# Rebalancing of weight-split work between the Pool and Vector engines, with new placement of weight leads, convolution taps, score heads and matmul parts in both blocks

A Trainium2 kernel in raw Bass, reviewed for correctness before it was run.

## The reference

~~~python
import jax, jax.numpy as jnp
from jax import lax
import numpy as np
import math
D_MODEL = 1024
BATCH = 1
SEQ = 512
DEPTH = 1
ATTN_HEADS = 8
HEAD_DIM = 64
ATTN_WIDTH = ATTN_HEADS * HEAD_DIM
CONV_WIDTH = D_MODEL - ATTN_WIDTH
CONV_KERNEL = 31
D_FF = 2816
FFN_KERNEL = 3
BLOCK_Q = 128
IN_WIDTH = 3 * ATTN_WIDTH + 2 * CONV_WIDTH
EPS = 1e-6
def rms_norm(x, g):
    xf = x.astype(jnp.float32)
    y = xf * lax.rsqrt(jnp.mean(xf * xf, axis=-1, keepdims=True) + EPS)
    return (y * g.astype(jnp.float32)).astype(x.dtype)
def layer_norm(x, g, b):
    xf = x.astype(jnp.float32)
    mu = jnp.mean(xf, axis=-1, keepdims=True)
    xc = xf - mu
    var = jnp.mean(xc * xc, axis=-1, keepdims=True)
    y = xc * lax.rsqrt(var + EPS) * g.astype(jnp.float32) + b.astype(jnp.float32)
    return y.astype(x.dtype)
def causal_depthwise_conv(x, w, b):
    k_width, channels = w.shape
    y = lax.conv_general_dilated(
        x, w[:, None, :].astype(x.dtype),
        window_strides=(1,), padding=[(k_width - 1, 0)],
        dimension_numbers=("NWC", "WIO", "NWC"),
        feature_group_count=channels)
    return y + b.astype(x.dtype)
def stick_breaking_attention(q, k, v):
    seq = q.shape[1]
    scale = q.shape[-1] ** -0.5
    outs = []
    for start in range(0, seq, BLOCK_Q):
        end = min(start + BLOCK_Q, seq)
        qb = q[:, start:end].astype(jnp.float32)
        kb = k[:, :end].astype(jnp.float32)
        vb = v[:, :end].astype(jnp.float32)
        z = jnp.einsum("bqhd,bkhd->bhqk", qb, kb) * scale
        t_idx = start + jnp.arange(end - start)[:, None]
        s_idx = jnp.arange(end)[None, :]
        mask = s_idx < t_idx
        log_beta = jax.nn.log_sigmoid(z)
        log_one_minus = jnp.where(mask, jax.nn.log_sigmoid(-z), 0.0)
        tail = lax.cumsum(log_one_minus, axis=3, reverse=True) - log_one_minus
        weights = jnp.where(mask, jnp.exp(log_beta + tail), 0.0)
        outs.append(jnp.einsum("bhqk,bkhd->bqhd", weights, vb))
    return jnp.concatenate(outs, axis=1).astype(v.dtype)
def first_inputs(seed: int = 0) -> dict:
    key = jax.random.key(seed)
    ks = jax.random.split(key, 16)
    f32 = jnp.float32
    out_scale = (2.0 * DEPTH) ** -0.5
    def nrm(k, shape, s):
        return jax.random.normal(k, shape, f32) * s
    return {
        "x": jax.random.normal(ks[0], (BATCH, SEQ, D_MODEL), f32),
        "norm1_g": 1.0 + nrm(ks[1], (DEPTH, D_MODEL), 0.02),
        "w_in": nrm(ks[2], (DEPTH, D_MODEL, IN_WIDTH), D_MODEL ** -0.5),
        "q_norm_g": 1.0 + nrm(ks[3], (DEPTH, HEAD_DIM), 0.02),
        "k_norm_g": 1.0 + nrm(ks[4], (DEPTH, HEAD_DIM), 0.02),
        "conv_dw_w": nrm(ks[5], (DEPTH, CONV_KERNEL, CONV_WIDTH), CONV_KERNEL ** -0.5),
        "conv_dw_b": nrm(ks[6], (DEPTH, CONV_WIDTH), 0.01),
        "conv_ln_g": 1.0 + nrm(ks[7], (DEPTH, CONV_WIDTH), 0.02),
        "conv_ln_b": nrm(ks[8], (DEPTH, CONV_WIDTH), 0.01),
        "w_out": nrm(ks[9], (DEPTH, D_MODEL, D_MODEL), D_MODEL ** -0.5 * out_scale),
        "norm2_g": 1.0 + nrm(ks[10], (DEPTH, D_MODEL), 0.02),
        "w_up": nrm(ks[11], (DEPTH, D_MODEL, 2 * D_FF), D_MODEL ** -0.5),
        "ffn_dw_w": nrm(ks[12], (DEPTH, FFN_KERNEL, D_FF), FFN_KERNEL ** -0.5),
        "ffn_dw_b": nrm(ks[13], (DEPTH, D_FF), 0.01),
        "w_down": nrm(ks[14], (DEPTH, D_FF, D_MODEL), D_FF ** -0.5 * out_scale),
    }
def first_block(x, norm1_g, w_in, q_norm_g, k_norm_g, conv_dw_w, conv_dw_b,
              conv_ln_g, conv_ln_b, w_out, norm2_g, w_up, ffn_dw_w, ffn_dw_b,
              w_down):
    bsz, seq, _ = x.shape
    splits = [ATTN_WIDTH, 2 * ATTN_WIDTH, 3 * ATTN_WIDTH, 3 * ATTN_WIDTH + CONV_WIDTH]
    for layer in range(DEPTH):
        h = rms_norm(x, norm1_g[layer])
        proj = h @ w_in[layer]
        q, k, v, glu_a, glu_b = jnp.split(proj, splits, axis=-1)
        q = rms_norm(q.reshape(bsz, seq, ATTN_HEADS, HEAD_DIM), q_norm_g[layer])
        k = rms_norm(k.reshape(bsz, seq, ATTN_HEADS, HEAD_DIM), k_norm_g[layer])
        v = v.reshape(bsz, seq, ATTN_HEADS, HEAD_DIM)
        attn = stick_breaking_attention(q, k, v).reshape(bsz, seq, ATTN_WIDTH)
        c = glu_a * jax.nn.sigmoid(glu_b)
        c = causal_depthwise_conv(c, conv_dw_w[layer], conv_dw_b[layer])
        c = jax.nn.silu(layer_norm(c, conv_ln_g[layer], conv_ln_b[layer]))
        mixed = jnp.concatenate([attn, c], axis=-1) @ w_out[layer]
        x = x + mixed
        h = rms_norm(x, norm2_g[layer])
        gate, val = jnp.split(h @ w_up[layer], 2, axis=-1)
        gate = jax.nn.silu(causal_depthwise_conv(gate, ffn_dw_w[layer], ffn_dw_b[layer]))
        x = x + (gate * val) @ w_down[layer]
    return x
MIX_WIDTH = D_MODEL
HG_HEADS = 4
HG_DK = 128
HG_DV = 128
HG_KEY_WIDTH = HG_HEADS * HG_DK
HG_VAL_WIDTH = HG_HEADS * HG_DV
HG_CHUNK = 64
ATT_HEADS = 8
ATT_KV_HEADS = 2
ATT_GROUP = ATT_HEADS // ATT_KV_HEADS
ATT_HD = 64
ATT_Q_WIDTH = ATT_HEADS * ATT_HD
ATT_KV_WIDTH = ATT_KV_HEADS * ATT_HD
WINDOW = 128
ATT_BLOCK = 128
HG_COLS = 2 * HG_KEY_WIDTH + 2 * HG_VAL_WIDTH
ATT_COLS = ATT_Q_WIDTH + 2 * ATT_KV_WIDTH
IN_COLS = HG_COLS + ATT_COLS
CONV_W = 3
def rmsnorm(x, w, eps=EPS):
    xf = x.astype(jnp.float32)
    inv = lax.rsqrt(jnp.mean(xf * xf, axis=-1, keepdims=True) + eps)
    return (xf * inv * w.astype(jnp.float32)).astype(x.dtype)
def hgrn2_chunkwise(q, k, v, log_f):
    B, S, H, DK = q.shape
    DV = v.shape[-1]
    n = S // HG_CHUNK
    def to_chunks(a):
        return a.astype(jnp.float32).reshape(B, n, HG_CHUNK, H, a.shape[-1]).transpose(1, 0, 3, 2, 4)
    qc, kc, vc, gc = to_chunks(q), to_chunks(k), to_chunks(v), to_chunks(log_f)
    causal = jnp.tril(jnp.ones((HG_CHUNK, HG_CHUNK), dtype=bool))[:, :, None]
    def step(state, inp):
        qi, ki, vi, gi = inp
        b = jnp.cumsum(gi, axis=2)
        rel = b[:, :, :, None, :] - b[:, :, None, :, :]
        decay = jnp.exp(jnp.where(causal, rel, -jnp.inf))
        scores = jnp.einsum('bhtk,bhsk,bhtsk->bhts', qi, ki, decay)
        intra = jnp.einsum('bhts,bhsv->bhtv', scores, vi)
        inter = jnp.einsum('bhtk,bhkv->bhtv', qi * jnp.exp(b), state)
        b_last = b[:, :, -1:, :]
        new_state = state * jnp.exp(b_last)[:, :, 0, :, None] + jnp.einsum(
            'bhsk,bhsv->bhkv', ki * jnp.exp(b_last - b), vi)
        return new_state, intra + inter
    state0 = jnp.zeros((B, H, DK, DV), jnp.float32)
    _, out = lax.scan(step, state0, (qc, kc, vc, gc))
    return out.transpose(1, 0, 3, 2, 4).reshape(B, S, H, DV)
def sliding_window_attention_with_sinks(q, k, v, sinks):
    B, S = q.shape[0], q.shape[1]
    nb = S // ATT_BLOCK
    scale = 1.0 / math.sqrt(ATT_HD)
    qb = q.astype(jnp.float32).reshape(B, nb, ATT_BLOCK, ATT_KV_HEADS, ATT_GROUP, ATT_HD)
    def band_keys(a):
        ap = jnp.pad(a.astype(jnp.float32), ((0, 0), (ATT_BLOCK, 0), (0, 0), (0, 0)))
        ap = ap.reshape(B, nb + 1, ATT_BLOCK, ATT_KV_HEADS, ATT_HD)
        return jnp.concatenate([ap[:, :-1], ap[:, 1:]], axis=2)
    kb, vb = band_keys(k), band_keys(v)
    scores = jnp.einsum('bnqhgd,bnkhd->bnhgqk', qb, kb) * scale
    qi = jnp.arange(ATT_BLOCK)[:, None]
    kj = jnp.arange(2 * ATT_BLOCK)[None, :]
    dist = qi + ATT_BLOCK - kj
    band = (dist >= 0) & (dist < WINDOW)
    key_pos = jnp.arange(nb)[:, None] * ATT_BLOCK + jnp.arange(2 * ATT_BLOCK)[None, :] - ATT_BLOCK
    mask = band[None] & (key_pos >= 0)[:, None, :]
    scores = jnp.where(mask[None, :, None, None], scores, -jnp.inf)
    sink = sinks.astype(jnp.float32).reshape(ATT_KV_HEADS, ATT_GROUP)[None, None, :, :, None, None]
    m = jnp.maximum(jnp.max(scores, axis=-1, keepdims=True), sink)
    p = jnp.exp(scores - m)
    denom = jnp.sum(p, axis=-1, keepdims=True) + jnp.exp(sink - m)
    out = jnp.einsum('bnhgqk,bnkhd->bnqhgd', p / denom, vb)
    return out.reshape(B, S, ATT_HEADS * ATT_HD)
def causal_depthwise_conv_2(a, w, b):
    C = a.shape[-1]
    y = lax.conv_general_dilated(
        a, w[:, None, :].astype(a.dtype), window_strides=(1,), padding=[(CONV_W - 1, 0)],
        dimension_numbers=('NWC', 'WIO', 'NWC'), feature_group_count=C)
    return y + b.astype(a.dtype)
def second_inputs(seed: int = 0) -> dict:
    key = jax.random.key(seed)
    ks = jax.random.split(key, 16)
    f32 = jnp.float32
    nrm = lambda k, shape, s: jax.random.normal(k, shape, f32) * s
    return {
        "x": jax.random.normal(ks[0], (BATCH, SEQ, D_MODEL), f32),
        "norm_mix_w": 1.0 + nrm(ks[1], (DEPTH, D_MODEL), 0.02),
        "w_in": nrm(ks[2], (DEPTH, D_MODEL, IN_COLS), D_MODEL ** -0.5),
        "b_attn": nrm(ks[3], (DEPTH, ATT_COLS), 0.02),
        "lb_logits": nrm(ks[4], (DEPTH + 1, HG_KEY_WIDTH), 0.1),
        "hg_norm_w": 1.0 + nrm(ks[5], (DEPTH, HG_DV), 0.02),
        "sinks": nrm(ks[6], (DEPTH, ATT_HEADS), 0.5),
        "w_out": nrm(ks[7], (DEPTH, MIX_WIDTH, D_MODEL), MIX_WIDTH ** -0.5),
        "norm_ffn_w": 1.0 + nrm(ks[8], (DEPTH, D_MODEL), 0.02),
        "w_gate": nrm(ks[9], (DEPTH, D_MODEL, D_FF), D_MODEL ** -0.5),
        "w_up": nrm(ks[10], (DEPTH, D_MODEL, D_FF), D_MODEL ** -0.5),
        "conv_w": nrm(ks[11], (DEPTH, CONV_W, D_FF), CONV_W ** -0.5),
        "conv_b": nrm(ks[12], (DEPTH, D_FF), 0.02),
        "w_down": nrm(ks[13], (DEPTH, D_FF, D_MODEL), D_FF ** -0.5),
        "final_norm_w": 1.0 + nrm(ks[14], (D_MODEL,), 0.02),
    }
def second_block(x, norm_mix_w, w_in, b_attn, lb_logits, hg_norm_w, sinks, w_out,
              norm_ffn_w, w_gate, w_up, conv_w, conv_b, w_down, final_norm_w):
    B, S, _ = x.shape
    lb_all = jnp.cumsum(jax.nn.softmax(lb_logits.astype(jnp.float32), axis=0), axis=0)[:DEPTH]
    h = x
    for l in range(DEPTH):
        u = rmsnorm(h, norm_mix_w[l])
        proj = u @ w_in[l]
        hq, hf, hi, hg, att = jnp.split(
            proj, [HG_KEY_WIDTH, 2 * HG_KEY_WIDTH, 2 * HG_KEY_WIDTH + HG_VAL_WIDTH, HG_COLS], axis=-1)
        lb = lb_all[l]
        f = lb + (1.0 - lb) * jax.nn.sigmoid(hf.astype(jnp.float32))
        log_f = jnp.log(f).reshape(B, S, HG_HEADS, HG_DK)
        k_hg = (1.0 - f).reshape(B, S, HG_HEADS, HG_DK)
        q_hg = hq.astype(jnp.float32).reshape(B, S, HG_HEADS, HG_DK) * (HG_DK ** -0.5)
        v_hg = hi.reshape(B, S, HG_HEADS, HG_DV)
        o_hg = hgrn2_chunkwise(q_hg, k_hg, v_hg, log_f)
        o_hg = rmsnorm(o_hg, hg_norm_w[l]).reshape(B, S, HG_VAL_WIDTH)
        o_hg = (o_hg * jax.nn.silu(hg.astype(jnp.float32))).astype(h.dtype)
        att = att + b_attn[l]
        aq, ak, av = jnp.split(att, [ATT_Q_WIDTH, ATT_Q_WIDTH + ATT_KV_WIDTH], axis=-1)
        o_att = sliding_window_attention_with_sinks(
            aq.reshape(B, S, ATT_HEADS, ATT_HD),
            ak.reshape(B, S, ATT_KV_HEADS, ATT_HD),
            av.reshape(B, S, ATT_KV_HEADS, ATT_HD),
            sinks[l]).astype(h.dtype)
        mix = jnp.concatenate([o_hg, o_att], axis=-1)
        h = h + mix @ w_out[l]
        v = rmsnorm(h, norm_ffn_w[l])
        gate = causal_depthwise_conv_2(v @ w_gate[l], conv_w[l], conv_b[l])
        h = h + (jax.nn.silu(gate) * (v @ w_up[l])) @ w_down[l]
    return rmsnorm(h, final_norm_w)
def setup_inputs(seed=0):
    out = dict(first_inputs(seed))
    for name, value in second_inputs(seed + 1).items():
        if name != "x":
            out[name + "_2"] = value
    return out
def reference(
    x, norm1_g, w_in, q_norm_g, k_norm_g, conv_dw_w, conv_dw_b, conv_ln_g, conv_ln_b, w_out,
    norm2_g, w_up, ffn_dw_w, ffn_dw_b, w_down, norm_mix_w_2, w_in_2, b_attn_2, lb_logits_2,
    hg_norm_w_2, sinks_2, w_out_2, norm_ffn_w_2, w_gate_2, w_up_2, conv_w_2, conv_b_2, w_down_2,
    final_norm_w_2,
):
    x = first_block(
        x, norm1_g, w_in, q_norm_g, k_norm_g, conv_dw_w, conv_dw_b, conv_ln_g, conv_ln_b, w_out,
        norm2_g, w_up, ffn_dw_w, ffn_dw_b, w_down,
    )
    return second_block(
        x, norm_mix_w_2, w_in_2, b_attn_2, lb_logits_2, hg_norm_w_2, sinks_2, w_out_2,
        norm_ffn_w_2, w_gate_2, w_up_2, conv_w_2, conv_b_2, w_down_2, final_norm_w_2,
    )
_drawn_inputs = setup_inputs
def setup_inputs(seed=0):
    import zlib
    import numpy as np
    out = dict(_drawn_inputs(seed))
    spreads = {}
    factors = {'norm1_g': 3.983,
     'q_norm_g': 8.0,
     'k_norm_g': 8.0,
     'conv_dw_b': 4.268,
     'conv_ln_g': 5.813,
     'conv_ln_b': 8.0,
     'norm2_g': 4.181,
     'ffn_dw_b': 8.0,
     'norm_mix_w_2': 3.323,
     'b_attn_2': 47.008,
     'hg_norm_w_2': 18.988,
     'sinks_2': 64.0,
     'norm_ffn_w_2': 12.406,
     'conv_b_2': 17.893,
     'final_norm_w_2': 22.957}
    for name, (base, spread) in spreads.items():
        noise = np.random.default_rng([zlib.crc32(name.encode()), seed]).standard_normal(out[name].shape)
        drawn = base * np.exp(spread * noise) if base else spread * noise
        out[name] = __import__('jax').numpy.asarray(drawn.astype(out[name].dtype))
    for name, factor in factors.items():
        out[name] = (out[name] * factor).astype(out[name].dtype)
    return out
~~~

## The kernel before

This version passed the check below.

Parts that the change does not touch are left out, as marked.

~~~python
from contextlib import ExitStack
import concourse.bass as bass
from concourse import mybir
ALU = mybir.AluOpType
ACT = mybir.ActivationFunctionType
F32 = mybir.dt.float32
F32R = mybir.dt.float32r
I32 = mybir.dt.int32
AX = mybir.AxisListType
P = 128
SEQ = 512
TT = SEQ // P
DM = 1024
KD = DM // P
DFF = 2816
KF = DFF // P
NUP = KF // 2
EPS = 1e-6
CK = 31
CT = 4
PAD = CK - 1
NEG = -1e30
U_IN, U_OUT, U_UP, U_DOWN = 0, 20, 28, 72
TURN_BANK = (6, 7, 4, 5)
U_IN2, U_OUT2, U_UP2, U_DOWN2, U_END = 94, 116, 124, 168, 190
C_N1, C_N2, C_NM, C_NF = 0, 8, 16, 24
C_CB, C_LG, C_LB, C_LL, C_HG = 32, 36, 40, 44, 52
C_FB, C_FB2, C_QG, C_KG, C_BA = 53, 75, 97, 98, 99
PROWS = (105, 66, 66, 124)
NPROW = 18
OUT_BANK = (0, 1, 2, 3, 6, 7, 2, 3)
AH = 8
Q_TILE, K_TILE = (4, 5, 0, 1), (6, 7, 2, 3)
QK_TILE = {8: 4, 9: 5, 10: 6, 11: 7, 12: 0, 13: 1, 14: 2, 15: 3}
SCALED = (4, 6, 5, 7, 0, 2, 1, 3)
SCALE_BANK = (0, 1, 2, 3, 7, 6, 7, 6)
VALUE_BANK = (7, 6, 7, 6)
GC = 27
FILL = (1, 3, 5, 7, 12, 17, 22, 27)
FILL_K = (4, 4) * 4 + (2, 2, 1, 2, 1) * 4
STATS = (0, 1, 4, 11, 14)
GATE_LEAD = (7, 9, 11, 13)
OWN_REST = {9: U_IN2 + 18, 12: U_IN2 + 19, 16: U_IN2 + 20, 20: U_IN2 + 21,
            22: U_OUT2, 24: U_OUT2 + 1, 28: U_OUT2 + 2, 32: U_OUT2 + 3}
ZOFF = (0, 640, 1024, 512)
ZLEN = (512, 384, 256, 128)
ZW = 1280
def hybrid_blocks_kernel(
    nc, x, norm1_g, w_in, q_norm_g, k_norm_g, conv_dw_w, conv_dw_b, conv_ln_g, conv_ln_b, w_out,
    norm2_g, w_up, ffn_dw_w, ffn_dw_b, w_down, norm_mix_w_2, w_in_2, b_attn_2, lb_logits_2,
    hg_norm_w_2, sinks_2, w_out_2, norm_ffn_w_2, w_gate_2, w_up_2, conv_w_2, conv_b_2, w_down_2,
    final_norm_w_2, out,
):
    with ExitStack() as ctx:
        def sb(name, shape, dt=F32, stack=ctx):
            return stack.enter_context(nc.sbuf_tensor(name, shape, dt))
        def sem(name):
            return ctx.enter_context(nc.semaphore(name))
        xT = sb("xT", [P, KD, SEQ])
        h_hi = sb("h_hi", [P, KD, SEQ], F32R)
        h_lo = sb("h_lo", [P, KD, SEQ], F32R)
        w_raw = sb("w_raw", [P, 2, 2 * DM])
        w_hi = sb("w_hi", [P, 4, DM], F32R)
        w_lo = sb("w_lo", [P, 4, DM], F32R)
        ident = sb("ident", [P, P])
        ones = sb("ones", [P, P])
        par = sb("par", [P, 4, P])
        small = sb("small", [P, 64])
        stat, rstd, ss0, mhalf = (small[:, 4 * n:4 * n + 4] for n in range(4))
        sinkb, gq8 = small[:, 16:24], small[:, 24:25]
        ssf = small[:, 32:40]
        sq = sb("sq", [P, 2, SEQ])
        diag = sb("diag", [P, TT, P])
        htmp = sb("htmp", [P, 2, SEQ])
# ... lines 75 to 131 left out
        ps = ctx.enter_context(nc.psum_tensor("ps", [P, 8, SEQ], F32))
# ... lines 133 to 164 left out
        s_hlo = sem("s_hlo")
        s_take = sem("s_take")
        s_glu = sem("s_glu")
        s_tap = sem("s_tap")
        s_qsq = sem("s_qsq")
        s_qst = sem("s_qst")
# ... lines 171 to 281 left out
        def is_down(u):
            return U_DOWN <= u < U_IN2 or U_DOWN2 <= u < U_END
        block = ctx.enter_context(nc.Block())
        @block.sync
        def _(sp):
# ... lines 287 to 330 left out
            for n, c0 in enumerate((2560, 2048, 2304, 512, 768, 0, 256, 1024, 1280, 1536, 1792)):
                pair(U_IN2 // 2 + n, cols(w_in_2, c0))
            for n in range(4):
                pair(U_OUT2 // 2 + n, cols(w_out_2, 256 * n))
            up(w_gate_2, w_up_2, 0, U_UP2)
            sp.dma_start(gfin, final_norm_w_2.rearrange("(l n) -> l n", l=1).to_broadcast([P, DM])).then_inc(s_gf, 16)
# ... lines 337 to 349 left out
        def _(pool):
# ... lines 351 to 361 left out
            pool.memset(l32[:], 1.0 / 32).then_inc(s_const, 1)
            pool.wait_ge(s_const, 10)
            pool.affine_select(out=sel[:], in_=sel[:], compare_op=ALU.is_ge, fill=0.0, base=0,
                               pattern=[[0, 4], [-64, 32]], channel_multiplier=1).then_inc(s_const, 1)
            pool.affine_select(out=nmask[:], in_=nmask[:], compare_op=ALU.is_gt, fill=NEG, base=0,
                               pattern=[[1, P]], channel_multiplier=-1).then_inc(s_const, 1)
            pool.affine_select(out=ntri_f[:], in_=ntri_f[:], compare_op=ALU.is_ge, fill=0.0, base=0,
                               pattern=[[-1, P]], channel_multiplier=1).then_inc(s_const, 1)
            pool.wait_ge(s_const, 13)
            pool.affine_select(out=sel[:], in_=sel[:], compare_op=ALU.is_ge, fill=0.0, base=63,
                               pattern=[[0, 4], [64, 32]], channel_multiplier=-1).then_inc(s_const, 1)
            for t in range(TT):
                pool.wait_ge(s_v0, t + 1)
                pool.tensor_tensor(rstd[:, t:t + 1], stat[:, t:t + 1], mhalf[:, t:t + 1], ALU.pow).then_inc(s_r0, 1)
            def rest(at, i=0):
                pool.wait_ge(s_hi, at + 4 * i + 1)
                down = is_down(at)
                pool.tensor_tensor(unit_view(w_lo, at, down), unit_raw(at, down),
                                   unit_view(w_hi, at, down).bitcast(F32), ALU.subtract).then_inc(s_lo, 1)
            def rests(u0, n):
                if n >= 8:
                    with pool.Fori(0, n // 4) as i:
                        for c in range(4):
                            rest(u0 + c, i)
                    u0, n = u0 + 4 * (n // 4), n % 4
                for c in range(n):
                    rest(u0 + c)
            def inverse_root(n):
                pool.wait_ge(s_var, n)
                pool.tensor_tensor(rstd[:], stat[:], mhalf[:], ALU.pow).then_inc(s_rstd, 1)
            pool.wait_ge(s_lo, 2)
            rests(U_IN + 2, 2)
            rests(U_IN + 4, 16)
            rests(U_OUT, 4)
            inverse_root(1)
            def add_squares(n, m):
                pool.wait_ge(s_sq, 8 * (n - 1) + m + 1)
                if m > 1:
                    pool.wait_ge(s_acc, 5 * (n - 1) + m - 1)
                pool.tensor_tensor(htmp[:, 0, :], htmp[:, 0, :], sq[:, m % 2, :], ALU.add).then_inc(s_acc, 1)
            def projected(n, u0):
                for m in range(KD - 1):
                    rests(u0 + m, 1)
                    if 1 <= m <= 5:
                        add_squares(n, m)
            projected(1, U_OUT + 4)
            inverse_root(2)
            rests(U_UP + 3, 1)
            rests(U_UP + 4, 40)
            rests(U_DOWN, 22)
            rests(U_IN2, 2)
            for m in range(1, 6):
                add_squares(2, m)
            inverse_root(3)
            pool.wait_ge(s_diag, 3)
            rests(U_IN2 + 2, 2)
            pool.wait_ge(s_used, U_IN2)
            steps = [s_gc, 0]
            def link(ins):
                steps[1] += 1
                ins.then_inc(s_gc, 1)
                pool.wait_ge(s_gc, steps[1])
            link(pool.memset(lmask[:], 0))
            for lv in range(7):
                m = 1 << lv
# ... lines 427 to 440 left out
            assert steps[1] == GC
            rests(U_IN2 + 4, 14)
            def times_queries(i):
                j, m = i // 8, 1 << (i % 8 - 1)
# ... lines 445 to 452 left out
            inverse_root(7)
            projected(3, U_OUT2 + 4)
            inverse_root(8)
            rests(U_UP2 + 3, 1)
            rests(U_UP2 + 4, 40)
            rests(U_DOWN2, 22)
            for t in range(TT):
                pool.wait_ge(s_var, 9 + t)
# ... lines 461 to 465 left out
        def _(act):
# ... lines 467 to 503 left out
            for i in range(2):
                for c in range(4):
                    u = 4 * i + c
                    act.wait_ge(s_used, u + 1)
                    if c < 2:
                        act.activation(cy[:, 2 * i + c, :], ps[:, c, :], ACT.Sigmoid).then_inc(s_take, 1)
                    else:
                        act.activation(glu[:, 2 * i + c - 2, PAD:PAD + SEQ], ps[:, c, :], ACT.Copy).then_inc(s_take, 1)
                    lead(u + 4)
            def take_qk(u, bank):
                act.wait_ge(s_used, u + 1)
                act.activation(qk[:, QK_TILE[u], :], ps[:, bank, :], ACT.Copy).then_inc(s_take, 1)
            def square_qk(u, n):
                act.wait_ge(s_take, n)
                act.activation(sqk(u % 4), qk[:, QK_TILE[u], :], ACT.Square).then_inc(s_qsq, 1)
            def scale_root(g):
# ... lines 520 to 522 left out
                act.activation(nvar[:, 1, :], nvar[:, 1, :], ACT.Exp, scale=-0.5).then_inc(s_qr, 1)
            def value(t):
                if t < TT - 1:
                    act.wait_ge(s_vt, t + 1)
                else:
                    act.wait_ge(s_used, 20)
                act.activation(vtok[:, t, :], ps[:, VALUE_BANK[t], :], ACT.Copy).then_inc(s_vc, 1)
            def front(h):
                z = zslot(h)
                act.wait_ge(s_z, h + 1)
                if h >= 6:
                    act.wait_ge(s_pv, 1)
                act.activation(z, zps(h), ACT.Abs).then_inc(s_ab, 1)
                act.wait_ge(s_ab, 2 * h + 1)
                act.activation(z, z, ACT.Exp, scale=-1.0).then_inc(s_ab, 1)
                act.wait_ge(s_ab, 2 * h + 2)
                act.activation(z, z, ACT.Ln, bias=1.0).then_inc(s_l, 1)
            def weights(h):
                act.wait_ge(s_tail, h + 1)
                act.activation(zslot(h), zps(h), ACT.Exp).then_inc(s_w, 1)
            def attended_hi(p):
                act.wait_ge(s_pv, p + 1)
                act.activation(h_hi[:, p, :], ps[:, 7, :], ACT.Copy).then_inc(s_mhi, 1)
            for u in range(8, 12):
                take_qk(u, u % 4)
                if u < 11:
                    lead(u + 4)
                square_qk(u, u + 1)
            lead(15)
            table(6)
            scale_root(0)
            take_qk(12, 6)
            lead(16)
            act.wait_ge(s_qst, 1)
            square_qk(12, 13)
            take_qk(13, 7)
            lead(17)
            square_qk(13, 14)
            front(0)
            front(1)
            take_qk(14, 6)
            lead(18)
            square_qk(14, 15)
            weights(0)
            take_qk(15, 7)
            square_qk(15, 16)
            lead(19)
            weights(1)
            scale_root(1)
            front(2)
            front(3)
            value(0)
            value(1)
            weights(2)
            weights(3)
            front(4)
            front(5)
            value(2)
            value(3)
            lead(20)
            lead(21)
            weights(4)
            lead(22)
            lead(23)
            weights(5)
            attended_hi(0)
            front(6)
            attended_hi(1)
            front(7)
# ... lines 592 to 685 left out
            def take(n, out_ap, in_ap, func=ACT.Copy, **kw):
                act.wait_ge(s_used, U_IN2 + n + 1)
                act.activation(out_ap, in_ap, func, **kw).then_inc(s_take2, 1)
            lead(U_IN2 + 4)
            act.wait_ge(s_kv, 2)
            take(0, kT[:, 0, :], ps[:, 0, :], ACT.Identity, bias=bias(4))
# ... lines 692 to 694 left out
            for half in range(2):
                act.dma_start(kT[64 * half:64 * half + 64, 1, :],
                              kT[64 - 64 * half:128 - 64 * half, 0, :]).then_inc(s_ks, 16)
            lead(U_IN2 + 5)
            def queries(c):
                take(2 + c, aq[:, c, :], ps[:, (c + 2) % 4, :], ACT.Identity, bias=bias(c))
                lead(U_IN2 + 6 + c)
            queries(0)
            queries(1)
# ... lines 704 to 724 left out
            for n in range(8):
# ... lines 726 to 729 left out
                if n == 7:
                    lead(U_IN2 + 10 + n)
                if n < 4:
                    take(6 + n, kk[:, n, :], ps[:, n, :])
                else:
                    take(6 + n, qq[:, n - 4, :], ps[:, n - 4, :], scale=float(P) ** -0.5)
                if n < 7:
                    lead(U_IN2 + 10 + n)
                for half in range(1 if n < 2 else 0, 2):
                    act.wait_ge(s_tr, n + 1)
# ... lines 740 to 762 left out
                    if j >= 2:
                        act.wait_ge(s_yn, j - 1)
                    act.activation(htmp[:, j % 2, :], ps[:, 6, :], ACT.Copy).then_inc(s_oc, 1)
                    act.wait_ge(s_oc, 2 * j + 1)
                    act.activation(sq[:, j % 2, :], htmp[:, j % 2, :], ACT.Square).then_inc(s_oc, 1)
            def copy_between(j):
                act.wait_ge(s_ofp, j + 1)
                if j >= 2:
                    act.wait_ge(s_pvh, j - 1)
                act.activation(off[:, j % 2, 0:4, :].rearrange("p c n -> p (c n)"), ps[:, 6, :], ACT.Copy).then_inc(s_ofc, 1)
                act.activation(off[:, j % 2, 4:6, :].rearrange("p c n -> p (c n)"), ps[:, 7, 0:2 * P], ACT.Copy).then_inc(s_ofc, 1)
            for i in range(32):
                j, lv = i // 8, i % 8
                if lv == 0 and j:
                    copy_between(j - 1)
                if lv == 0:
                    between(j)
                if lv:
                    act.wait_ge(s_dif, 7 * j + lv)
                    act.activation(ee[:, i % 3, :], ee[:, i % 3, :], ACT.Exp).then_inc(s_e, 1)
                if j:
                    after(i - 8)
                if i in FILL:
                    t = FILL.index(i)
                    if t < 3:
                        act.wait_ge(s_vh, t + 1)
                        act.activation(vh[:, t, :], ps[:, t, :], ACT.Copy).then_inc(s_take2, 1)
                    elif t == 3:
                        act.wait_ge(s_used, U_IN2 + 18)
                        act.activation(vh[:, t, :], ps[:, t, :], ACT.Copy).then_inc(s_take2, 1)
                    else:
                        take(14 + t, aq[:, t - 4, :], ps[:, t - 4, :])
                        lead(U_OUT2 + t - 4)
                if i in GATE_LEAD:
                    lead(U_IN2 + 18 + GATE_LEAD.index(i))
            copy_between(3)
            act.wait_ge(s_take2, 22)
            for j in range(4):
                act.activation(aq[:, j, :], aq[:, j, :], ACT.Silu).then_inc(s_gsil, 1)
            after(26)
            for j in range(4):
                act.wait_ge(s_g2, j + 1)
                act.activation(h_hi[:, j, :], kk[:, j, :], ACT.Copy).then_inc(s_g2hi, 1)
            projected(3, U_OUT2 + 4, C_NF)
            ffn(1, U_UP2, 2, C_FB2)
            down(4, U_DOWN2, False)
            def token_squares(t, half):
                act.wait_ge(s_x, 24 + 2 * t + half + 1)
                if t:
                    act.wait_ge(s_ssf, 2 * t + half - 1)
                act.activation(chunks(cv[:, half, :]), tok(t, half), ACT.Square, scale=1.0 / 32.0,
                               accum_out=ssf[:, 2 * t + half:2 * t + half + 1]).then_inc(s_ssf, 1)
            def token_scaled(t):
                act.wait_ge(s_rstd, 9 + t)
                act.activation(chunks(obuf[:, 2 * t + 1, :]), tok(t, 1), ACT.Copy, scale=rstd[:, t:t + 1]).then_inc(s_rs, 1)
            for t in range(TT):
                token_squares(t, 0)
                if t:
                    token_scaled(t - 1)
                token_squares(t, 1)
            act.wait_ge(s_rstd, 12)
            act.wait_ge(s_yg, 2)
            act.activation(obuf[:, 7, :], obuf[:, 7, :], ACT.Copy, scale=rstd[:, 3:4]).then_inc(s_fin3, 1)
        @block.vector
        def _(dve):
            counts = {}
            def link(ins, s, base=0):
# ... lines 830 to 857 left out
            token_scale(3)
            def rest(at):
                dve.wait_ge(s_hi, at + 1)
                dve.tensor_tensor(unit_view(w_lo, at, False), unit_raw(at, False),
                                  unit_view(w_hi, at, False).bitcast(F32), ALU.subtract).then_inc(s_lo, 1)
            for k in range(KD):
                if k < 2:
                    rest(k)
                dve.wait_ge(s_hhi, k + 1)
                dve.scalar_tensor_tensor(h_lo[:, k, :], ps[:, 4 + k % 4, :], par[:, 0, C_N1 + k:C_N1 + k + 1],
# ... lines 868 to 887 left out
            def normalize(n, rb_n, gcol, bank):
                def rest(k):
                    dve.wait_ge(s_hhi, KD * n + k + 1)
                    dve.tensor_tensor(h_lo[:, k, :], htmp[:, k % 2, :], h_hi[:, k, :].bitcast(F32),
                                      ALU.subtract).then_inc(s_hlo, 1)
                dve.wait_ge(s_rb, rb_n)
                for k in range(KD):
# ... lines 895 to 898 left out
                    if k >= 1:
                        rest(k - 1)
                rest(KD - 1)
            def gain_lo(n, gcol, ks):
                for k in ks:
# ... lines 904 to 907 left out
            def gate(i):
                dve.wait_ge(s_take, 4 * i + 4)
                for c in range(2):
                    j = 2 * i + c
# ... lines 912 to 914 left out
            def tap(i, n, c):
                j = 2 * i + c
                total = ps[:, 6 + c, :] if i == 0 else cy[:, j, :]
                if n == 0:
                    dve.tensor_scalar(total, glu[:, j, 0:SEQ], par[:, 3, j:j + 1],
                                      par[:, 0, C_CB + j:C_CB + j + 1], ALU.mult, ALU.add).then_inc(s_tap, 1)
                    return
                dve.wait_ge(s_tap, 2 * CK * i + 2 * n + c - 1)
                dve.scalar_tensor_tensor(cy[:, j, :] if n == PAD else total, glu[:, j, n:n + SEQ],
                                         par[:, 3, 4 * n + j:4 * n + j + 1], total,
                                         ALU.mult, ALU.add).then_inc(s_tap, 1)
            def taps(i, n0, n1):
                for n in range(n0, n1):
                    for c in range(2):
# ... lines 929 to 936 left out
                link(dve.tensor_scalar(nvar[:, 2, :], nvar[:, 2, :], -0.5, 1.5, ALU.mult, ALU.add), s_qv)
                link(dve.tensor_tensor(nvar[:, 1, :], nvar[:, 1, :], nvar[:, 2, :], ALU.mult), s_qv)
            def scale_qk(n):
                j = SCALED[n]
                w = gq8[:, 0:1] if j in Q_TILE else par[:, 0, C_KG:C_KG + 1]
                dve.wait_ge(s_qb, n + 1)
                dve.scalar_tensor_tensor(qk[:, j, :], qk[:, j, :], w, ps[:, SCALE_BANK[n], :],
                                         ALU.mult, ALU.mult).then_inc(s_qn, 1)
            def head(h):
                z = zslot(h)
                dve.wait_ge(s_l, h + 1)
                link(dve.scalar_tensor_tensor(z, zps(h), 0.0, z, ALU.max, ALU.add), s_sp)
                if h >= 2:
                    dve.wait_ge(s_tail, h - 1)
                link(dve.tensor_copy(sp_hi[:, h % 2, :], z), s_sp)
                dve.tensor_tensor(sp_lo[:, h % 2, :], z, sp_hi[:, h % 2, :].bitcast(F32),
                                  ALU.subtract).then_inc(s_spl, 1)
            def attended_lo(p):
                dve.wait_ge(s_mhi, p + 1)
                dve.tensor_tensor(h_lo[:, p, :], ps[:, 7, :], h_hi[:, p, :].bitcast(F32),
                                  ALU.subtract).then_inc(s_mlo, 1)
            gate(0)
            taps(0, 0, CK)
            gate(1)
            taps(1, 0, 2)
            scale_variance(0)
            taps(1, 2, 3)
            scale_refine(0)
            taps(1, 3, 4)
            dve.wait_ge(s_cdve, 5)
            for n in range(4):
                scale_qk(n)
            taps(1, 4, 10)
            head(0)
            head(1)
            taps(1, 10, 14)
            scale_variance(1)
            taps(1, 14, 15)
            scale_refine(1)
            taps(1, 15, 16)
            head(2)
            head(3)
            taps(1, 16, 19)
            scale_qk(4)
            scale_qk(5)
            taps(1, 19, 21)
            scale_qk(6)
            scale_qk(7)
            taps(1, 21, 26)
            head(4)
            head(5)
            taps(1, 26, CK)
            attended_lo(0)
            dve.wait_ge(s_lp0, 1)
            dve.tensor_copy(nvar[:, 0, :], ps[:, 6, :]).then_inc(s_lpd, 1)
            dve.wait_ge(s_mean, 1)
            for c in range(CT):
                dve.tensor_tensor(cy[:, c, :], cy[:, c, :], ps[:, 6, :], ALU.subtract).then_inc(s_lc, 1)
            head(6)
            attended_lo(1)
            head(7)
            attended_lo(2)
            dve.wait_ge(s_stat, 1)
            variance(ps[:, 6, 0:TT], CT * P)
            spread(1)
            dve.wait_ge(s_rb, 1)
            for c in range(CT):
                dve.tensor_tensor(cy[:, c, :], cy[:, c, :], ps[:, 6, :], ALU.mult).then_inc(s_ly, 1)
            attended_lo(3)
            for c in range(CT):
                dve.wait_ge(s_chi, c + 1)
                dve.tensor_tensor(h_lo[:, CT + c, :], cy[:, c, :], h_hi[:, CT + c, :].bitcast(F32),
                                  ALU.subtract).then_inc(s_clo, 1)
            def residual(m, bank, sem, value):
                dve.wait_ge(sem, value)
                dve.tensor_tensor(xT[:, m, :], xT[:, m, :], ps[:, bank, :], ALU.add).then_inc(s_x, 1)
            def norm(n, rb_n, gcol):
                dve.wait_ge(s_stat, STATS[n] + 3)
                variance(ps[:, 4, 0:TT], DM)
                if gcol is not None:
                    spread(rb_n)
                    normalize(n, rb_n, gcol, 5)
            def norm_later(n, rb_n, gcol, lay):
                gain_lo(n, gcol, range(1, KD))
                dve.wait_ge(s_stat, STATS[n] + 3)
                variance(ps[:, 4, 0:TT], DM)
                spread(rb_n)
                if lay:
                    dve.wait_ge(s_scaled, 4 * NUP)
                dve.wait_ge(s_rb, rb_n)
                dve.tensor_copy(rbs[:], ps[:, 5, :]).then_inc(s_rbs, 1)
# ... lines 1028 to 1063 left out
            RAW_LO = (1, 3, 4, 6)
# ... lines 1065 to 1068 left out
            def down(end):
                for m in range(KD - 1):
                    residual(m, (m + 4) % 8, s_out, m + 1)
                    if m in RAW_LO:
                        raw_lo(RAW_LO.index(m))
                residual(KD - 1, 3, s_used, end)
                raw_lo(4)
                raw_lo(5)
            ffn(0)
            down(U_IN2)
            dve.wait_ge(s_stat, STATS[2] + 3)
            variance(ps[:, 4, 0:TT], DM)
# ... lines 1081 to 1087 left out
            for n in range(2):
                dve.wait_ge(s_used, U_IN2 + n + 1)
                dve.tensor_tensor(ps[:, n, :], ps[:, n, :], rbs[:], ALU.mult).then_inc(s_kv, 1)
            l0, l1 = (par[:, 0, C_LL + 4 * r:C_LL + 4 * r + 4] for r in range(2))
# ... lines 1092 to 1217 left out
            for i in range(34):
# ... lines 1219 to 1224 left out
                if i in OWN_REST:
                    rest(OWN_REST[i])
                if i < 32:
                    if i % 8 == 0:
# ... lines 1229 to 1254 left out
            for m in range(KD):
                residual(m, m % 4, s_used, U_OUT2 + m + 1)
                if m == 2:
                    gain_lo(3, C_NF, range(1))
# ... lines 1259 to 1303 left out
        def _(pe):
# ... lines 1305 to 1360 left out
            for k in range(KD):
                pe.wait_ge(s_hlo, k + 1)
                for c in range(2):
                    if k == 0 and c == 1:
                        pe.wait_ge(s_lo, 2)
                    unit_mms(c, U_IN + c, k, k == 0, k == KD - 1, used=(k == KD - 1))
                if k < 4:
                    scaled_transposes(k + 4)
# ... lines 1369 to 1373 left out
            pe.transpose(ps[:, 5, 0:P], sel[:].rearrange("p a n -> p (a n)"), ident[:]).then_inc(s_pp, 1)
            unit(U_IN + 2, 2)
            pe.wait_ge(s_par, 5)
            unit(U_IN + 3, 3)
            for u in range(4, 12):
                pe.wait_ge(s_take, u - 3)
                unit(U_IN + u, u % 4)
            def values(t, done, ks=range(KD), bank=None):
                bank = t if bank is None else bank
# ... lines 1383 to 1395 left out
            def spread_scale(n):
# ... lines 1397 to 1402 left out
                pe.matmul(ps[:, SCALE_BANK[n], :], selT[row:row + 32, :], nvar[row:row + 32, 1, :],
                          start=True, stop=True, skip_group_check=True).then_inc(s_qb, 1)
            def scores(heads):
                for h in heads:
                    if h >= 2:
# ... lines 1408 to 1418 left out
            def tails(h):
                pe.wait_ge(s_spl, h + 1)
                for b in range(4):
                    for b2 in range(b, 4):
                        o = ZOFF[b] + P * (b2 - b)
                        for part in (sp_hi, sp_lo):
                            mm = pe.matmul(zps(h)[:, o:o + ZLEN[b2]], (ntri if b2 == b else nones)[:],
                                           part[:, h % 2, ZOFF[b2]:ZOFF[b2] + ZLEN[b2]],
                                           start=False, stop=False, skip_group_check=True)
                mm.then_inc(s_tail, 1)
            def outputs(p):
                pe.wait_ge(s_w, 2 * p + 2)
                if p:
# ... lines 1432 to 1439 left out
            def sums(bank, src, start, done):
                for t in range(TT):
                    mm = pe.matmul(ps[:, bank, t:t + 1], src[:, t * P:(t + 1) * P], ones[:, 0:1],
                                   start=(start and t == 0), stop=done, skip_group_check=True)
                mm.then_inc(s_stat, 1)
            def part(u, bank, ks):
                pe.wait_ge(s_lo, U_IN + u + 1)
                for k in ks:
                    unit_mms(bank, U_IN + u, k, k == 0, k == KD - 1, used=(k == KD - 1))
            def mix(m, ks, first, last):
                pe.wait_ge(s_lo, U_OUT + m + 1)
                for k in ks:
                    unit_mms(OUT_BANK[m], U_OUT + m, k, first and k == ks[0], last and k == ks[-1],
                             used=(last and k == ks[-1]))
            def value_rows(t, ks=range(KD)):
                if ks[0] == 0:
                    pe.wait_ge(s_lo, 20)
                    if t == 0:
                        pe.wait_ge(s_take, 16)
                    elif t == 1:
                        pe.wait_ge(s_qv, 6)
                    else:
                        pe.wait_ge(s_qn, 5 + t)
                values(t, s_vt, ks, VALUE_BANK[t])
            def channel_sums(weight, src, sem):
                for c in range(CT):
                    mm = pe.matmul(ps[32 * c:32 * c + 32, 6, :], weight, src(c), start=True, stop=True,
                                   skip_group_check=True)
                mm.then_inc(sem, 1)
            pe.wait_ge(s_tap, 2 * CK)
            part(12, 6, range(4))
            statistics(0, 4)
            part(12, 6, range(4, 8))
            part(13, 7, range(4))
            pe.wait_ge(s_cdve, 6)
            for n in range(4):
                spread_scale(n)
            part(13, 7, range(4, 8))
            pe.wait_ge(s_qn, 4)
            scores((0, 1))
            pe.wait_ge(s_take, 13)
            part(14, 6, range(8))
            pe.wait_ge(s_take, 14)
            part(15, 7, range(4))
            tails(0)
            part(15, 7, range(4, 8))
            tails(1)
            pe.wait_ge(s_take, 15)
            statistics(1, 6)
            scores((2, 3))
            value_rows(0)
            value_rows(1)
            tails(2)
            spread_scale(4)
            spread_scale(5)
            tails(3)
            spread_scale(6)
            spread_scale(7)
            value_rows(2, range(4))
            pe.wait_ge(s_qn, 8)
            scores((4, 5))
            value_rows(2, range(4, 8))
            value_rows(3)
            tails(4)
            tails(5)
            pe.wait_ge(s_vc, 4)
            outputs(0)
            pe.wait_ge(s_tap, 4 * CK)
            channel_sums(lnone[:], lambda c: cy[:, c, :], s_lp0)
            scores((6, 7))
            pe.wait_ge(s_lpd, 1)
            pe.matmul(ps[:, 6, :], l32[:], nvar[:, 0, :], start=True, stop=True, skip_group_check=True).then_inc(s_mean, 1)
            outputs(1)
            tails(6)
            outputs(2)
            pe.wait_ge(s_lsq, CT)
            channel_sums(ones[:, 0:32], sqk, s_lp)
            tails(7)
            pe.wait_ge(s_lpc, 1)
            for t in range(TT):
                mm = pe.matmul(ps[:, 6, t:t + 1], nvar[:, 2, t * P:(t + 1) * P], l32[:, 0:1],
                               start=(t == 0), stop=True, skip_group_check=True)
            mm.then_inc(s_stat, 1)
            pe.wait_ge(s_w, 7)
            pe.wait_ge(s_mlo, 3)
            for m in range(3):
                mix(m, range(3), True, False)
            spread(1, 6)
            outputs(3)
            mix(3, range(3), True, False)
            pe.wait_ge(s_mlo, 4)
            for m in range(4):
                mix(m, range(3, 4), False, False)
            def stream_sums(n, m):
                if m == 5:
                    pe.wait_ge(s_acc, 5 * n)
                    sums(4, htmp[:, 0, :], True, False)
                else:
                    pe.wait_ge(s_sq, 8 * (n - 1) + m + 1)
                    sums(4, sq[:, m % 2, :], False, m == KD - 1)
            pe.wait_ge(s_clo, CT)
            for m in range(4):
                mix(m, range(4, KD), False, True)
            for m in range(4, KD):
                if m >= 6:
# ... lines 1545 to 1649 left out
            pe.wait_ge(s_x, 14)
            pair_first(U_IN2, 2, (0, 1), {1: norm_sums, 3: lambda: spread(3, 5)}, raw=True)
            pe.wait_ge(s_x, 16)
            pair_first(U_IN2 + 2, 2, (2, 3))
            for c in range(2, 4):
                pe.wait_ge(s_take2, c - 1)
                unit(U_IN2 + 2 + c, c - 2)
                if c == 2:
                    pe.wait_ge(s_take2, 2)
# ... lines 1659 to 1683 left out
            def sliding_unit(n, ks):
                for k in ks:
                    unit_mms(n % 4, U_IN2 + 6 + n, k, k == 0, k == KD - 1, used=(k == KD - 1))
            for n in range(8):
                if 0 < n < 7:
                    sliding_scores(n + 1)
                pe.wait_ge(s_take2, (5, 6)[n] if n < 2 else n + 3)
                pe.wait_ge(s_lo, U_IN2 + 6 + n + 1)
                sliding_unit(n, range(3))
                if n == 0:
# ... lines 1694 to 1726 left out
            OFF_AT = (0, 4, 3)
# ... lines 1728 to 1748 left out
            def unit2(m, ks, first, last):
                for k in ks:
                    t_hi, t_lo, at = (h_hi, h_lo, k) if k < 4 else (m_hi, m_lo, k - 4)
                    whi, wlo = (unit_view(w, U_OUT2 + m, False)[:, k, :] for w in (w_hi, w_lo))
                    for n, (w, a) in enumerate(((whi, t_hi), (whi, t_lo), (wlo, t_hi))):
                        mm = pe.matmul(ps[:, m % 4, :], w, a[:, at, :], start=(first and k == ks[0] and n == 0),
# ... lines 1755 to 1757 left out
            def attention_part(m):
                pe.wait_ge(s_take2, 19 + m)
                pe.wait_ge(s_lo, U_OUT2 + m + 1)
                unit2(m, (4, 5, 6, 7), True, False)
            def fill(i):
# ... lines 1763 to 1770 left out
                if t < 4:
                    if i == 0:
                        pe.wait_ge(s_lo, U_IN2 + 18)
                    pe.wait_ge(s_take2, 10 + t + 1)
                    values(t, s_vh, ks)
                else:
                    at = U_IN2 + 14 + t
                    pe.wait_ge(s_lo, at + 1)
                    pe.wait_ge(s_take2, 14 + t - 3)
# ... lines 1780 to 1804 left out
            for m in range(KD):
                if m < 4:
                    unit2(m, (3,), False, True)
                else:
                    pe.wait_ge(s_x, 16 + m - 3)
                    pe.wait_ge(s_lo, U_OUT2 + m + 1)
                    unit2(m, (4, 5, 6, 7, 0), True, False)
                    if m == KD - 1:
# ... lines 1813 to 1817 left out
_INS = ["x", "norm1_g", "w_in", "q_norm_g", "k_norm_g", "conv_dw_w", "conv_dw_b", "conv_ln_g", "conv_ln_b", "w_out",
# ... lines 1819 to 1821 left out
def kernel(**inputs):
# ... lines 1823 to 1827 left out
    for name in _INS:
        a = np.ascontiguousarray(inputs[name])
        arrays[f"in_{name}"] = a
        args.append(nc.dram_tensor(f"in_{name}", a.shape, mybir.dt.from_np(a.dtype), kind="ExternalInput").ap())
    args.append(nc.dram_tensor("out_dram", (1, SEQ, DM), F32, kind="ExternalOutput").ap())
# ... lines 1833 to 1836 left out
~~~

## The change

The change shifts work so that the engines wait less on each other. In the first block, the Vector engine takes over the low halves of the last two input units, placed between convolution taps, while Pool stops two units earlier and resumes with the output units once all taps are done. Matmul parts, scores and heads are moved earlier to fill gaps around the query/key scaling and the layer-norm mean. In the second block, the Scalar engine's leads for the first output units move to later steps of the scan loop through one `UNIT_LEAD` table.

~~~diff
--- before.py
+++ after.py
@@ -38,9 +38,10 @@
 GC = 27
 FILL = (1, 3, 5, 7, 12, 17, 22, 27)
 FILL_K = (4, 4) * 4 + (2, 2, 1, 2, 1) * 4
 STATS = (0, 1, 4, 11, 14)
-GATE_LEAD = (7, 9, 11, 13)
+UNIT_LEAD = {7: U_IN2 + 18, 9: U_IN2 + 19, 11: U_IN2 + 20, 13: U_IN2 + 21,
+             16: U_OUT2, 19: U_OUT2 + 1, 25: U_OUT2 + 2, 29: U_OUT2 + 3}
 OWN_REST = {9: U_IN2 + 18, 12: U_IN2 + 19, 16: U_IN2 + 20, 20: U_IN2 + 21,
             22: U_OUT2, 24: U_OUT2 + 1, 28: U_OUT2 + 2, 32: U_OUT2 + 3}
 ZOFF = (0, 640, 1024, 512)
 ZLEN = (512, 384, 256, 128)
@@ -390,9 +391,10 @@
                 pool.wait_ge(s_var, n)
                 pool.tensor_tensor(rstd[:], stat[:], mhalf[:], ALU.pow).then_inc(s_rstd, 1)
             pool.wait_ge(s_lo, 2)
             rests(U_IN + 2, 2)
-            rests(U_IN + 4, 16)
+            rests(U_IN + 4, 14)
+            pool.wait_ge(s_tap, 4 * CK)
             rests(U_OUT, 4)
             inverse_root(1)
             def add_squares(n, m):
                 pool.wait_ge(s_sq, 8 * (n - 1) + m + 1)
@@ -551,12 +553,12 @@
             lead(15)
             table(6)
             scale_root(0)
             take_qk(12, 6)
-            lead(16)
             act.wait_ge(s_qst, 1)
             square_qk(12, 13)
             take_qk(13, 7)
+            lead(16)
             lead(17)
             square_qk(13, 14)
             front(0)
             front(1)
@@ -791,11 +793,10 @@
                         act.wait_ge(s_used, U_IN2 + 18)
                         act.activation(vh[:, t, :], ps[:, t, :], ACT.Copy).then_inc(s_take2, 1)
                     else:
                         take(14 + t, aq[:, t - 4, :], ps[:, t - 4, :])
-                        lead(U_OUT2 + t - 4)
-                if i in GATE_LEAD:
-                    lead(U_IN2 + 18 + GATE_LEAD.index(i))
+                if i in UNIT_LEAD:
+                    lead(UNIT_LEAD[i])
             copy_between(3)
             act.wait_ge(s_take2, 22)
             for j in range(4):
                 act.activation(aq[:, j, :], aq[:, j, :], ACT.Silu).then_inc(s_gsil, 1)
@@ -965,35 +966,37 @@
             taps(1, 3, 4)
             dve.wait_ge(s_cdve, 5)
             for n in range(4):
                 scale_qk(n)
-            taps(1, 4, 10)
+            taps(1, 4, 9)
             head(0)
             head(1)
-            taps(1, 10, 14)
+            rest(U_IN + 18)
+            taps(1, 9, 12)
+            rest(U_IN + 19)
             scale_variance(1)
-            taps(1, 14, 15)
+            taps(1, 12, 13)
             scale_refine(1)
-            taps(1, 15, 16)
+            taps(1, 13, 15)
             head(2)
             head(3)
-            taps(1, 16, 19)
+            taps(1, 15, 17)
             scale_qk(4)
             scale_qk(5)
-            taps(1, 19, 21)
+            taps(1, 17, 19)
             scale_qk(6)
             scale_qk(7)
-            taps(1, 21, 26)
+            taps(1, 19, 28)
             head(4)
             head(5)
-            taps(1, 26, CK)
+            taps(1, 28, CK)
             attended_lo(0)
             dve.wait_ge(s_lp0, 1)
             dve.tensor_copy(nvar[:, 0, :], ps[:, 6, :]).then_inc(s_lpd, 1)
+            head(6)
             dve.wait_ge(s_mean, 1)
             for c in range(CT):
                 dve.tensor_tensor(cy[:, c, :], cy[:, c, :], ps[:, 6, :], ALU.subtract).then_inc(s_lc, 1)
-            head(6)
             attended_lo(1)
             head(7)
             attended_lo(2)
             dve.wait_ge(s_stat, 1)
@@ -1469,17 +1472,17 @@
             pe.wait_ge(s_tap, 2 * CK)
             part(12, 6, range(4))
             statistics(0, 4)
             part(12, 6, range(4, 8))
-            part(13, 7, range(4))
+            part(13, 7, range(8))
             pe.wait_ge(s_cdve, 6)
             for n in range(4):
                 spread_scale(n)
-            part(13, 7, range(4, 8))
+            pe.wait_ge(s_take, 13)
+            part(14, 6, range(4))
             pe.wait_ge(s_qn, 4)
             scores((0, 1))
-            pe.wait_ge(s_take, 13)
-            part(14, 6, range(8))
+            part(14, 6, range(4, 8))
             pe.wait_ge(s_take, 14)
             part(15, 7, range(4))
             tails(0)
             part(15, 7, range(4, 8))
@@ -1503,14 +1506,14 @@
             tails(4)
             tails(5)
             pe.wait_ge(s_vc, 4)
             outputs(0)
+            scores((6, 7))
             pe.wait_ge(s_tap, 4 * CK)
             channel_sums(lnone[:], lambda c: cy[:, c, :], s_lp0)
-            scores((6, 7))
+            outputs(1)
             pe.wait_ge(s_lpd, 1)
             pe.matmul(ps[:, 6, :], l32[:], nvar[:, 0, :], start=True, stop=True, skip_group_check=True).then_inc(s_mean, 1)
-            outputs(1)
             tails(6)
             outputs(2)
             pe.wait_ge(s_lsq, CT)
             channel_sums(ones[:, 0:32], sqk, s_lp)
~~~

## The check

The check is the build for the chip, then a run in the instruction-level simulator with its race detector on. The run must end, and the outputs must be finite and agree with the reference within bounds. The ways it can end:

A. it passes
B. a data race: two accesses to the same memory (SBUF, PSUM or DRAM) that nothing orders, a PSUM bank conflict among them
C. a semaphore race: a wait that different increments can meet, or an increment or clear that is not ordered with a wait and can change what the wait sees
D. deadlock or hang: instructions wait on each other for ever, whether the build finds the cycle, the simulator stops, or the run times out
E. NaN or inf turns up in an output or on the way
F. wrong values: finite, but they differ from the reference by more than the check allows
G. a read of memory that was never written or still holds another tile's data, or an access out of bounds
H. the build refuses the kernel: no space, an operand or instruction that the hardware rules do not allow, or a check of the builder such as low-precision accumulation
I. the chip stops the program with an error

## The review, before the run

**`s_lo`, the riskiest item.** Waiters read it as "all units up to this number have their low half". That holds only if its increments happen in unit order. Until now Pool did units 4 to 19 alone, after `pool.wait_ge(s_lo, 2)`. Now Pool does 4 to 17 (`rests(U_IN + 4, 14)`: three `Fori` trips, then 16 and 17), and Vector does 18 and 19.

- **Vector before Pool's unit 20:** closed by `pool.wait_ge(s_tap, 4 * CK)`. That is 124, exactly the number of taps, and both Vector rests come before the last tap.
- **Pool's unit 15 before Vector's 18:** `rest(U_IN + 18)` needs `lead(18)`, which needs raw pair 9. With two raw slots, that load must wait until units 14 and 15 are finished, so `s_lo` has reached 16. PE's `part(15, ...)` is therefore safe.
- **Pool's 16 and 17 before Vector's 18 and 19:** no line found. Vector waits only on `s_hi` (19, then 20). `lead(18)` follows `take_qk(14, 6)`, which needs `s_used` 15. `lead(19)` follows `take_qk(15, 7)`, which needs `s_used` 16. Neither involves Pool's low halves of 16 or 17. The heads before `rest(18)` wait on `s_l`, which leads back to scores and units up to 14.

From 16, counts 17 and 18 can therefore be reached as 16+17, 16+18 or even 18+19. PE's `value_rows` waits for 20, which needs all four and is safe.

The load of raw pair 10 (units 20, 21) reuses the slot of units 16 and 17. Its wait is in omitted lines, but it should be `s_lo` >= 18. Vector's increments can meet that wait while Pool still reads the raw data of unit 17.

In time Pool is probably ahead: two exponential fronts stand between `lead(17)` and `lead(18)`. Values would then be right, but only timing makes them so. The "Architecture" page of the Trainium skill says engines run in parallel and synchronize only through semaphores.

The older hand-over at `U_IN2 + 18` had a full chain: PE waits `s_lo` for `U_IN2 + 18`, then `s_used`, then Scalar's take, then `lead`, then Vector. The new one has no such chain.

**`w_hi` and `w_lo` slots.** Safe. `lead(16)` and `lead(17)` follow takes that wait for `s_used` 13 and 14. `rest(18)` and `rest(19)` overwrite slots 2 and 3 after `s_used` 15 and 16, carried by `s_hi`.

**`UNIT_LEAD`.** In the new table the leads come in unit order. Output leads at 16, 19, 25, 29 follow the takes at 12, 17, 22, 27 that free their slots. Vector's matching rests are at 22, 24, 28, 32. Scalar at step 29 needs differences only up to Vector step 29, so no cycle is visible. The positions of `attention_part` are omitted, which leaves a small doubt.

**PSUM.**
- `part(13, 7, range(8))` uses bank 7 after `s_tap` 62.
- Unit 14 writes bank 6 after `s_take` 13. Splitting it around `scores((0, 1))` is harmless if scores stay in banks 0 to 5.
- `scores((0, 1))` still waits `s_qn` 4, so the scale banks have been read.
- `outputs(1)` writes bank 7 while Vector copies bank 6. The mean matmul still waits `s_lpd`.

**Deadlock in the moved heads.** `head(6)` now precedes the `s_mean` wait. It needs `front(6)`, hence `scores((6, 7))`, now issued before the `s_tap` wait, and `s_pv` 1 from `outputs(0)`. `s_mean` needs `outputs(1)`, hence `attended_lo(0)`, which is earlier in Vector's stream. No cycle. Pool's new wait on taps is safe too: the taps need heads up to 5 and none of Pool's output rests.

**Tap ranges.** 4–9, 9–12, 12–13, 13–15, 15–17, 17–19, 19–28, 28–31 are contiguous, so no tap is lost or doubled.

**Numerics and shapes.** Same operations on the same views; `rest` passes `False` for a unit that is not a down unit. Safe.

**Least trust:** the unordered `s_lo` increments of Pool's units 16/17 against Vector's 18/19, with the raw-buffer load waiting between them.

A 30%, B 8%, C 52%, D 5%, E 1%, F 1%, G 1%, H 1%, I 1%

Forecast: C

## The result

The version failed with a semaphore race.

~~~text
SemaphoreRace: DVE (I-2286) increments semaphore 103:s_lo from 18 to 19 and is not ordered after SP (I-95)'s wait for it >= 18, which can be met by Pool (I-356) (incremented it to 17), Pool (I-358) (incremented it to 18) and also by Pool (I-356) (incremented it to 17) and this update: on hardware the wait may pass after either.
~~~

## The repair

A later version passed the same check. Against the failing version:

~~~diff
--- before.py
+++ after.py
@@ -964,18 +964,19 @@
             taps(1, 2, 3)
             scale_refine(0)
             taps(1, 3, 4)
             dve.wait_ge(s_cdve, 5)
             for n in range(4):
                 scale_qk(n)
             taps(1, 4, 9)
             head(0)
             head(1)
+            dve.wait_ge(s_lo, 18)
             rest(U_IN + 18)
             taps(1, 9, 12)
             rest(U_IN + 19)
             scale_variance(1)
             taps(1, 12, 13)
             scale_refine(1)
             taps(1, 13, 15)
             head(2)
             head(3)
~~~

## Why

`s_lo` counts units whose low half is done, and its waiters treat the count as a unit number. That reading holds only if the increments come in unit order.

Before the change Pool made every increment from unit 2 to unit 19, so its program order kept them in unit order. After it, `rests(U_IN + 4, 14)` ends Pool's share at unit 17. Vector takes the next two with `rest(U_IN + 18)` and `rest(U_IN + 19)`.

**The count.**
- Units 0 and 1 come from Vector, and Pool continues after `pool.wait_ge(s_lo, 2)`. Units 2 and 3 bring the count to 4.
- In `rests(U_IN + 4, 14)` three loop trips of four cover units 4 to 15 and bring it to 16. The two left over, units 16 and 17, are written out after the loop.
- These two make the values 17 and 18, so they match Pool's I-356 and I-358.
- The increment from 18 to 19 is then the first of Vector's two new ones in program order, unit 18: I-2286.

**The race.** Vector's `rest` waits only for `s_hi`, which for unit 18 must reach 19. The shown path to it is `lead(18)`, after `take_qk(14, 6)`, which needs `s_used` 15. No shown line on that path waits for Pool's low half of unit 17.

Vector may therefore increment after unit 16 but before unit 17. The count reaches 18 from unit 16 plus unit 18, and SP's wait for 18 passes although unit 17 is not finished. This is the pair the message names: I-356 "and this update".

In the run Vector found the counter already at 18, so Pool was ahead. The checker objects because nothing makes that order certain.

The change does guard the other end of the hand-over. `pool.wait_ge(s_tap, 4 * CK)` waits for 124 taps, and both Vector rests precede the last tap, so Pool's unit 20 cannot come before them. The start of the hand-over had no such wait.

**The repair.** It is one line, `dve.wait_ge(s_lo, 18)`, placed before `rest(U_IN + 18)`. Before that point only Vector's own units 0 and 1 and Pool's units 2 to 17 can have raised the counter, so 18 means that unit 17 is finished. Vector's increment now always comes after Pool's I-358, and SP's wait can be met in only one way.

Unit 19 follows on the same engine and needs no second wait. This is a real order, not a silenced check. The version with only this line added passed, so the moved taps, heads, matmul parts and `UNIT_LEAD` positions did not have to change.

**Not settled.** SP's I-95 is in omitted lines. The likely meaning is the load of units 20 and 21 into the half of `w_raw` that held units 16 and 17: `w_raw` has two slots of `2 * DM`, and 18 is the count at which that pair should be free. The message also names only one wrong combination. Whether units 18 and 19 could both have overtaken Pool's unit 16 is not shown.

## On a chip

It could do harm on a chip if Vector finished unit 18 before Pool finished unit 17: SP would pass its wait early and, if that wait guards the raw slot, could overwrite the raw weights that Pool is still reading and give unit 17 a wrong low half. In the simulated order Pool came first, so harm depends on timing. This rests on the code, in which the SP line is not shown, and on the Trainium skill's page "Trainium Architecture — The Big Picture", by which the engines run in parallel and only semaphores synchronize them.

## The review in hindsight

The review was right, and named the failing increments and the value of the wait before the run. The deciding step was to take each hand-over between Pool and Vector as its own question and look for the line that orders it. That gave "**Pool's 16 and 17 before Vector's 18 and 19:** no line found", while it found the two neighbouring hand-overs closed, one by the wait on `s_tap` and one by the reuse of the raw slots.

It then looked for a wait that the loose order could satisfy too early. It put one at `s_lo` >= 18, for the load into the slot of units 16 and 17, although SP's wait is in omitted lines. The message names an SP wait of that value.

It also kept "Values would then be right" apart from the verdict. In the run the increments came in the harmless order, and the check still failed.

Its combination 18+19 is not confirmed by the message, which names only 16+17 and 16+18.

## What to carry to other kernels

When part of a counted sequence moves from one engine to another, check both ends of the hand-over: wherever a wait for a count could be met by either engine's increments, the new engine's first increment should be ordered after the old engine's last, and the old engine's next after the new engine's last. A wait on a different semaphore orders the increments of the shared counter only if what it waits for comes after the other engine's last increment; the wait on `s_tap` did so here, and no shown line made the wait for the unit's input do so. For each waiter, ask which sets of increments can reach its value; if there is more than one set, a wait on the counter itself just before the new engine's first increment can restore the order, as it did here.
